# Out projection: order of the Winograd operand loads, grouping of the last row pairs, and the layer-norm statistics of the final row blocks

A Trainium2 kernel in Tile, reviewed for correctness before it was run.

## The reference

~~~python
import jax, jax.numpy as jnp
from jax import lax
import numpy as np
D_MODEL = 1024
BATCH = 1
SEQ = 1024
DEPTH = 1
MLA_HEADS = 4
QK_NOPE_DIM = 128
QK_ROPE_DIM = 64
QK_DIM = QK_NOPE_DIM + QK_ROPE_DIM
V_HEAD_DIM = 128
Q_LORA_RANK = 512
KV_LORA_RANK = 256
MLA_WIDTH = MLA_HEADS * V_HEAD_DIM
ROPE_THETA = 10000.0
Q_BLOCK = 128
POOL_WINDOWS = (2, 4, 8, 16)
POOL_GROUPS = len(POOL_WINDOWS)
POOL_WIDTH = D_MODEL - MLA_WIDTH
POOL_GROUP_DIM = POOL_WIDTH // POOL_GROUPS
MIX_WIDTH = MLA_WIDTH + POOL_WIDTH
IN_SPLITS = (Q_LORA_RANK, KV_LORA_RANK, QK_ROPE_DIM, MLA_WIDTH, POOL_WIDTH, POOL_WIDTH)
IN_WIDTH = sum(IN_SPLITS)
RMS_EPS = 1e-6
LN_EPS = 1e-5
kernel_name = "hybrid_mla_multiscale_pool_deepnorm"
def rms_norm(x, g):
    xf = x.astype(jnp.float32)
    inv = lax.rsqrt(jnp.mean(xf * xf, axis=-1, keepdims=True) + RMS_EPS)
    return (xf * inv).astype(x.dtype) * g
def layer_norm(x, g, b):
    xf = x.astype(jnp.float32)
    mu = jnp.mean(xf, axis=-1, keepdims=True)
    var = jnp.mean(jnp.square(xf - mu), axis=-1, keepdims=True)
    return ((xf - mu) * lax.rsqrt(var + LN_EPS)).astype(x.dtype) * g + b
def rope_cos_sin(positions, dtype):
    half = QK_ROPE_DIM // 2
    inv_freq = ROPE_THETA ** (-jnp.arange(half, dtype=jnp.float32) / half)
    ang = positions.astype(jnp.float32)[..., None] * inv_freq
    return jnp.cos(ang).astype(dtype), jnp.sin(ang).astype(dtype)
def apply_rope(t, cos, sin):
    t1, t2 = jnp.split(t, 2, axis=-1)
    return jnp.concatenate([t1 * cos - t2 * sin, t1 * sin + t2 * cos], axis=-1)
def mla_branch(x_q, x_kv, k_rope_raw, positions, q_norm_g, w_uq, kv_norm_g, w_ukv):
    B, S, _ = x_q.shape
    cos, sin = rope_cos_sin(positions, x_q.dtype)
    q = (rms_norm(x_q, q_norm_g) @ w_uq).reshape(B, S, MLA_HEADS, QK_DIM)
    q_nope, q_rope = q[..., :QK_NOPE_DIM], q[..., QK_NOPE_DIM:]
    q_rope = apply_rope(q_rope, cos[:, :, None, :], sin[:, :, None, :])
    kv = (rms_norm(x_kv, kv_norm_g) @ w_ukv).reshape(B, S, MLA_HEADS, QK_NOPE_DIM + V_HEAD_DIM)
    k_nope, v = kv[..., :QK_NOPE_DIM], kv[..., QK_NOPE_DIM:]
    k_rope = apply_rope(k_rope_raw, cos, sin)
    scale = QK_DIM ** -0.5
    nb = S // Q_BLOCK
    qn_b = q_nope.reshape(B, nb, Q_BLOCK, MLA_HEADS, QK_NOPE_DIM).transpose(1, 0, 2, 3, 4)
    qr_b = q_rope.reshape(B, nb, Q_BLOCK, MLA_HEADS, QK_ROPE_DIM).transpose(1, 0, 2, 3, 4)
    pos_b = positions.reshape(B, nb, Q_BLOCK).transpose(1, 0, 2)
    neg = jnp.finfo(jnp.float32).min
    def attend(args):
        qn, qr, pq = args
        s = (jnp.einsum('bqhd,bkhd->bhqk', qn, k_nope)
             + jnp.einsum('bqhr,bkr->bhqk', qr, k_rope)).astype(jnp.float32) * scale
        mask = pq[:, None, :, None] >= positions[:, None, None, :]
        p = jax.nn.softmax(jnp.where(mask, s, neg), axis=-1)
        return jnp.einsum('bhqk,bkhd->bqhd', p.astype(v.dtype), v)
    o = lax.map(attend, (qn_b, qr_b, pos_b))
    return o.transpose(1, 0, 2, 3, 4).reshape(B, S, MLA_WIDTH)
def pool_branch(u, pool_w, pool_scale):
    B, S, _ = u.shape
    uf = u.astype(jnp.float32).reshape(B, S, POOL_GROUPS, POOL_GROUP_DIM)
    cs = jnp.concatenate([jnp.zeros((B, 1, POOL_GROUPS, POOL_GROUP_DIM), jnp.float32),
                          jnp.cumsum(uf, axis=1)], axis=1)
    hi = jnp.arange(S) + 1
    means = []
    for g, w in enumerate(POOL_WINDOWS):
        lo = jnp.maximum(hi - w, 0)
        cnt = (hi - lo).astype(jnp.float32)[None, :, None]
        means.append((cs[:, hi, g] - cs[:, lo, g]) / cnt)
    pooled = jnp.stack(means, axis=2) - uf
    mixed = jnp.einsum('bsgc,gcd->bsgd', pooled.astype(u.dtype), pool_w)
    return mixed.reshape(B, S, POOL_WIDTH) * pool_scale
def setup_inputs(seed: int = 0) -> dict:
    key = jax.random.key(seed)
    ks = jax.random.split(key, 12)
    beta = (8.0 * DEPTH) ** -0.25
    nrm = jax.random.normal
    return {
        "x": nrm(ks[0], (BATCH, SEQ, D_MODEL), jnp.float32),
        "positions": jnp.broadcast_to(jnp.arange(SEQ, dtype=jnp.int32), (BATCH, SEQ)),
        "w_in": nrm(ks[1], (D_MODEL, IN_WIDTH), jnp.float32) * D_MODEL ** -0.5,
        "q_norm_g": 1.0 + 0.05 * nrm(ks[2], (Q_LORA_RANK,), jnp.float32),
        "w_uq": nrm(ks[3], (Q_LORA_RANK, MLA_HEADS * QK_DIM), jnp.float32) * Q_LORA_RANK ** -0.5,
        "kv_norm_g": 1.0 + 0.05 * nrm(ks[4], (KV_LORA_RANK,), jnp.float32),
        "w_ukv": nrm(ks[5], (KV_LORA_RANK, MLA_HEADS * (QK_NOPE_DIM + V_HEAD_DIM)), jnp.float32) * KV_LORA_RANK ** -0.5,
        "pool_w": nrm(ks[6], (POOL_GROUPS, POOL_GROUP_DIM, POOL_GROUP_DIM), jnp.float32) * POOL_GROUP_DIM ** -0.5,
        "pool_scale": 1.0 + 0.1 * nrm(ks[7], (POOL_WIDTH,), jnp.float32),
        "w_out": nrm(ks[8], (MIX_WIDTH, D_MODEL), jnp.float32) * (MIX_WIDTH ** -0.5) * beta,
        "ln_g": 1.0 + 0.05 * nrm(ks[9], (DEPTH, D_MODEL), jnp.float32),
        "ln_b": 0.02 * nrm(ks[10], (DEPTH, D_MODEL), jnp.float32),
    }
def reference(x, positions, w_in, q_norm_g, w_uq, kv_norm_g, w_ukv, pool_w, pool_scale, w_out, ln_g, ln_b):
    alpha = (2.0 * DEPTH) ** 0.25
    splits = [int(c) for c in np.cumsum(IN_SPLITS)[:-1]]
    for layer in range(DEPTH):
        h = x @ w_in
        x_q, x_kv, k_rope_raw, gate_a, u_pool, gate_b = jnp.split(h, splits, axis=-1)
        y_a = mla_branch(x_q, x_kv, k_rope_raw, positions, q_norm_g, w_uq, kv_norm_g, w_ukv) * jax.nn.silu(gate_a)
        y_b = pool_branch(u_pool, pool_w, pool_scale) * jax.nn.silu(gate_b)
        mix = jnp.concatenate([y_a, y_b], axis=-1) @ w_out
        x = layer_norm(alpha * x + mix, ln_g[layer], ln_b[layer])
    return x
_drawn_inputs = setup_inputs
def setup_inputs(seed=0):
    import zlib
    import numpy as np
    out = dict(_drawn_inputs(seed))
    spreads = {}
    factors = {'q_norm_g': 8.0, 'kv_norm_g': 8.0, 'pool_scale': 3.105, 'ln_b': 2.924}
    for name, (base, spread) in spreads.items():
        noise = np.random.default_rng([zlib.crc32(name.encode()), seed]).standard_normal(out[name].shape)
        drawn = base * np.exp(spread * noise) if base else spread * noise
        out[name] = __import__('jax').numpy.asarray(drawn.astype(out[name].dtype))
    for name, factor in factors.items():
        out[name] = (out[name] * factor).astype(out[name].dtype)
    return out
~~~

## The kernel before

This version passed the check below.

Parts that the change does not touch are left out, as marked.

~~~python
import heapq
from contextlib import ExitStack
from fractions import Fraction
import concourse.bass as bass
import concourse.tile as tile
from concourse import mybir
BF16 = mybir.dt.bfloat16
F32 = mybir.dt.float32
F32R = mybir.dt.float32r
I32 = mybir.dt.int32
AF = mybir.ActivationFunctionType
ALU = mybir.AluOpType
AX = mybir.AxisListType
P = 128
S = 1024
KD = 8
NH = 4
NB = S // P
SCALE = 192.0 ** -0.5
ALPHA = 2.0 ** 0.25
RMS_EPS = 1e-6
LN_EPS = 1e-5
NEG = -(2.0 ** 120)
PI = 3.14159265358979
WINDOWS = (2, 4, 8, 16)
N_BIG = 41
N_F32 = 13
LOADED = 18300.0
SCRATCH = 1024
UNIT_ORDER = (2, 3, 4, 0, 6, 5, 1, 7)
SIDE_AT = (9, 12, 16, 28, 20, 22, 25, 29)
WO_AT = (2, 3, 4, 5)
TAIL = (0, 320, 512, 768, 1024)
LAG = 3
PS_KINDS = {
# ... lines 36 to 40 left out
C_ID, C_ONE, C_INV, C_CNT, C_HALF, C_END = 0, 128, 256, 257, 272, 280
C_MASK, C_ALL = 280, 408
# ... lines 43 to 64 left out
class Planner:
    ENGINES = ("tensor", "vector", "scalar", "gpsimd", "sync")
    LAT = {
# ... lines 68 to 76 left out
    def tile(self, pool, kind, count, shape, dt):
        names = self.pools.setdefault(kind, (count, []))[1]
        k = len(names)
        if self.plan is None:
            tag = f"plan{shape[1]}" if kind in PS_KINDS else kind
            t = pool.tile(shape, dt, tag=tag, bufs=1, name=f"{kind}_{k}")
        elif kind in PS_KINDS:
            b = PS_KINDS[kind][1][self.plan["slot"][kind, k]]
            t = pool.tile([P, 2, 512] if b < 2 else [P, 512], dt, tag=f"place{b}", bufs=1, name=f"{kind}_{k}")
# ... lines 86 to 89 left out
        else:
            t = pool.tile(shape, dt, tag=f"{kind}_{self.plan['slot'][kind, k]}", bufs=1, name=f"{kind}_{k}")
# ... lines 92 to 172 left out
    def schedule(self, t0):
# ... lines 174 to 223 left out
        for _ in ops:
# ... lines 225 to 257 left out
            for q in follow[o.i]:
# ... lines 259 to 264 left out
                if not q.open:
                    waiting[q.eng].append(q)
        return {
            "end": max(o.end for o in ops),
# ... lines 269 to 271 left out
    def issue(self):
        last = {}
        for _, o in sorted(zip(self.plan["start"], self.ops), key=lambda x: (x[0], x[1].i)):
            fn, args, kw = o.call
            ins = fn(*args, **kw).ins
            if o.eng in last:
                self.tc.add_manual_dep(
# ... lines 279 to 283 left out
class Acc:
    def __init__(self, tiles):
# ... lines 286 to 290 left out
        self.banks = [(self.bank(n), slice(n * 512, n * 512 + 512)) for n in range(2)]
    def bank(self, n):
        return self.tiles[0][:, n, :] if len(self.tiles) == 1 else self.tiles[n]
class Layer:
    def __init__(self, ctx, tc, d, out, plans):
        self.tc, self.nc, self.d, self.out, self.plans = tc, tc.nc, d, out, plans
        c = ctx.enter_context(tc.tile_pool(name="const", bufs=1))
        man = ctx.enter_context(tc.tile_pool(name="man", bufs=1))
        self.cst = c.tile([P, C_END], F32, name="cst")
        self.prm = c.tile([P, 10], F32, name="prm")
        self.pp = c.tile([93, 2, 11], I32, name="pp")
        self.cmp = c.tile([93, 11], F32, name="cmp")
        self.viol = c.tile([93, 1], F32, name="viol")
        self.flag = c.tile([1, 1], I32, name="flag")
        self.warm = c.tile([P, 256], BF16, name="warm")
        self.one = c.tile([93, 1], F32, name="one")
        self.maskf = c.tile([P, 128], F32, name="maskf")
        self.small = c.tile([P, 96], F32, name="small")
        self.stats = c.tile([P, 36], F32, name="stats")
        self.ones_r = c.tile([P, 128], F32R, name="ones_r")
        self.r_parts = c.tile([P, 8], F32R, name="r_parts")
        self.lohi = c.tile([P, 2, 8], F32, name="lohi")
        self.m = [man.tile([P, S], F32, name=f"m{i}") for i in range(N_F32)]
        dram = ctx.enter_context(tc.tile_pool(name="spill", bufs=1, space=bass.MemoryType.DRAM))
        self.silu_d = [dram.tile([P, S], F32, name=f"silu_d{i}") for i in range(4)]
        self.trig_d = dram.tile([32, 2, S], F32, name="trig_d")
        self.wt_d = [dram.tile([P, 4 * 512], F32, name=f"wt_d{i}") for i in range(4)]
        self.yb_d = [dram.tile([P, S], F32, name=f"yb_d{i}") for i in range(4)]
# ... lines 319 to 324 left out
    def start(self):
# ... lines 326 to 339 left out
        with self.tc.tile_pool(name="psf", bufs=1, space=bass.MemoryType.PSUM) as pf:
            wu = pf.tile([P, 256], F32, name="warmup")
            for _ in range(12):
                nc.tensor.matmul(wu, self.warm[:, 0:128], self.warm, start=True, stop=True)
            ps = pf.tile([1, 1], F32, name="psflag")
            nc.tensor.matmul(ps, self.viol, self.one, start=True, stop=True)
            for _ in range(3):
                nc.tensor.matmul(wu, self.warm[:, 0:128], self.warm, start=True, stop=True)
            nc.vector.tensor_copy(self.flag, ps)
        return nc.values_load(self.flag[0:1, 0:1], min_val=0, max_val=1023)
# ... lines 350 to 355 left out
    def add(self, o, a, b):
        self.E.vector.tensor_tensor(out=o, in0=a, in1=b, op=ALU.add)
    def low(self, lo, src, hi, pool=False):
        eng = self.E.gpsimd if pool else self.E.vector
        eng.tensor_tensor(out=lo, in0=src, in1=hi.bitcast(F32), op=ALU.subtract)
    def split(self, h, l, src, pool=False):
        self.E.scalar.copy(h, src)
        self.low(l, src, h, pool)
# ... lines 364 to 367 left out
    def T(self, dt=F32R):
        return self.E.tile(self.big, "b", N_BIG, [P, S], dt)
    def F(self):
        return self.E.tile(None if self.plans else self.big, "f", N_F32, [P, S], F32)
    def acc(self):
        if self.stage == 1:
            return Acc([self.E.tile(self.ps, "x2", 1, [P, 2, 512], F32)])
        self.n_acc += 1
        if self.n_acc % 2:
            return Acc([self.E.tile(self.ps, "ap"[self.stage // 2] + "2", 2, [P, 2, 512], F32)])
        return Acc([self.bank(), self.bank()])
    def bank(self):
        kind = ("a1", "x1", "p1", "o1")[self.stage]
        return self.E.tile(self.ps, kind, len(PS_KINDS[kind][1]), [P, 512], F32)
    def mm(self, acc, w, x, nk, wk):
        for k in range(nk):
            for s, (a, b) in enumerate(((w[0], x[0][k]), (w[0], x[1][k]), (w[1], x[0][k]))):
                for n in range(2):
                    self.E.tensor.matmul(
                        acc.bank(n), a[:, wk(k)], b[:, n * 512 : n * 512 + 512],
                        start=(k == 0 and s == 0), stop=(k == nk - 1 and s == 2),
                    )
    def run(self, ctx, full):
# ... lines 391 to 393 left out
        self.big = ctx.enter_context(tc.tile_pool(name=f"big_{tag}", bufs=1))
        self.ps = ctx.enter_context(tc.tile_pool(name=f"ps_{tag}", bufs=1, space=bass.MemoryType.PSUM))
# ... lines 396 to 404 left out
        for k in range(KD):
            E.avail[m[k].tensor.name] = [(0, 1024, 5600.0 + 1720.0 * k)]
            E.avail.setdefault(m[8 + k // 3].tensor.name, []).append(
                ((k % 3) * 320, (k % 3) * 320 + 320, 4700.0 if k < 2 else 4600.0 + 1720.0 * k)
            )
# ... lines 410 to 420 left out
    PAIRS = (("a2", "a3"), ("u0", "g0"), ("u1", "g1"), ("u2", "g2"), ("u3", "g3"), ("q0", "q1"), ("q2", "q3"), ("kv0", "kv1"))
    W_IN = [n for p in PAIRS for n in p]
# ... lines 423 to 430 left out
    def load_pair(self, i):
        if i < len(self.PAIRS):
            self.raw[i] = [self.load(self.d["w_in"][self.W_IN.index(n)]) for n in self.PAIRS[i]]
    def prepare(self, i):
        if i >= len(self.PAIRS):
            return
        ra, rb = self.raw.pop(i)
        lo, hi = slice(0, 512), slice(512, 1024)
        h1, l1 = self.T(), self.T()
        self.split(h1, l1, ra)
# ... lines 441 to 451 left out
        self.left[i] = {
            "a11": (h1[:, lo], l1[:, lo]), "a12": (h1[:, hi], l1[:, hi]), "a22": (t[:, lo], t[:, hi]),
            "s1": (h2[:, lo], l2[:, lo]), "s2": (h2[:, hi], l2[:, hi]),
            "s3": (h3[:, lo], l3[:, lo]), "s4": (h3[:, hi], l3[:, hi]),
        }
    def multiply(self, i):
        E, left, right = self.E, self.left.pop(i), self.right
        def product(bank, a, b, first=True):
            for k in range(4):
                for s, (p, q) in enumerate(((0, 0), (0, 1), (1, 0))):
                    E.tensor.matmul(
                        bank, left[a][p][:, k * 128 : k * 128 + 128], right[b][k][q],
                        start=(first and k == 0 and s == 0), stop=(k == 3 and s == 2), skip_group_check=not first,
                    )
        c1, c2, t1, t2 = (self.F() for _ in range(4))
        lo, hi = slice(0, 512), slice(512, 1024)
        x, v = self.bank(), self.bank()
        product(x, "a11", "b11")
        E.scalar.copy(t1[:, lo], x)
        product(v, "a12", "b21")
        self.add(c1[:, lo], v, t1[:, lo])
        if i == 0:
            y = self.bank()
            product(y, "s4", "b22")
            E.scalar.copy(c1[:, hi], y)
        product(x, "s2", "t2", False)
        E.scalar.copy(t1[:, hi], x)
        if i == 0:
            self.add(t1[:, hi], t1[:, hi], c1[:, hi])
        y = self.bank()
        product(y, "s1", "t1")
        E.scalar.copy(t2[:, lo], y)
        product(x, "s3", "t3", False)
        E.scalar.copy(t2[:, hi], x)
        self.add(c2[:, hi], t2[:, hi], t2[:, lo])
        v = self.bank()
        product(v, "a22", "t4")
        self.sub(c2[:, lo], t2[:, hi], v)
        if i == 0:
            self.add(c1[:, hi], t2[:, lo], t1[:, hi])
            return c1, c2
        product(y, "s4", "b22", False)
        self.add(c1[:, hi], y, t1[:, hi])
        return c1, c2
    def right_sums(self):
        lo, hi = slice(0, 512), slice(512, 1024)
        m, right = self.m, self.right
        def put(name, j, raw):
# ... lines 500 to 502 left out
        for j in range(2):
            r1, r2, r3 = self.F(), self.F(), self.F()
            for i, c in enumerate((lo, hi)):
                a, b = m[2 * j + i], m[4 + 2 * j + i]
                self.sub(r1[:, c], a[:, hi], a[:, lo])
                self.sub(r2[:, c], b[:, hi], r1[:, c])
                self.sub(r3[:, c], b[:, hi], a[:, hi])
            put("t2", j, r2)
            put("t1", j, r1)
            put("t3", j, r3)
            for i, c in enumerate((lo, hi)):
                self.sub(r2[:, c], r2[:, c], m[4 + 2 * j + i][:, lo])
            put("t4", j, r2)
    def gate_a(self):
        E, m = self.E, self.m
        accs = [self.acc() for _ in range(3)]
        for _ in range(3):
            E.tensor.matmul(accs[1].bank(1)[:, 0:256], self.warm[:, 0:128], self.warm, start=True, stop=True)
        self.xs = []
        for k in range(KD):
# ... lines 523 to 526 left out
            if k < 4:
                c = slice((k % 2) * 512, (k % 2) * 512 + 512)
                self.xs.append([(h[:, c], l[:, c]) for h, l in halves])
            else:
                self.xs.append([tuple(x[:, n * 512 : n * 512 + 512] for x in t) for n in range(2)])
            w = self.T()
            raw, wh, wl = self.w_first(k), w[:, 0:320], w[:, 384:640]
            narrow = w[:, 256:384]
            if k == 0:
                E.vector.tensor_copy(wh, raw)
                for n, (h, l) in enumerate(self.xs[k]):
                    E.scalar.copy(h, m[k][:, n * 512 : n * 512 + 512])
                self.low(self.xs[k][0][1], m[k][:, 0:512], self.xs[k][0][0])
# ... lines 540 to 542 left out
            else:
                E.scalar.copy(wh, raw)
                if k < 4:
                    for n, (h, l) in enumerate(self.xs[k]):
                        E.scalar.copy(h, m[k][:, n * 512 : n * 512 + 512])
                    self.low(wl, raw[:, 0:256], wh[:, 0:256])
                    self.low(narrow[:, 64:128], raw[:, 256:320], narrow[:, 0:64])
                    for n, (h, l) in enumerate(self.xs[k]):
                        self.low(l, m[k][:, n * 512 : n * 512 + 512], h)
                else:
# ... lines 553 to 555 left out
            def mm(j, s, n):
# ... lines 557 to 560 left out
                E.tensor.matmul(
                    accs[j].bank(n), a, self.xs[k][n][x],
                    start=(k == 0 and s == 0), stop=(k == KD - 1 and s == last),
                )
# ... lines 565 to 573 left out
        self.right = {
            "b11": [xs[k][0] for k in range(4)], "b21": [xs[k][0] for k in range(4, 8)],
            "b22": [xs[k][1] for k in range(4, 8)],
        }
        E.vector.tensor_copy(self.ones_r, self.ones)
# ... lines 579 to 591 left out
    def tables(self):
        E = self.E
# ... lines 594 to 606 left out
        self.low(al, ang, ah)
        first = True
        for c in INV_2PI:
            for a in (ah.bitcast(F32), al.bitcast(F32)):
# ... lines 611 to 614 left out
                if not first:
                    self.add(turns, turns, fr)
                first = False
        sc = self.sc = pi[:, 512:1024]
        for off, o in ((0.0, 0), (0.25, 256)):
# ... lines 620 to 624 left out
    def spread(self):
        E = self.E
# ... lines 627 to 629 left out
        self.sin4, self.cos4 = self.F(), self.F()
        for i, t in enumerate((self.sin4, self.cos4)):
            E.sync.dma_start(t, self.trig_d[:, i, :].unsqueeze(0).to_broadcast([4, 32, S]))
    def rstd(self, squares, inv_n, dst, mult=None):
# ... lines 634 to 636 left out
        acc = self.acc()
        for i, t in enumerate((h, l)):
            for n in range(2):
                E.tensor.matmul(
                    acc.bank(n), self.ones_r, t[:, n * 512 : n * 512 + 512], start=(i == 0), stop=(i == 1)
                )
        for f, c in acc.parts:
# ... lines 644 to 666 left out
    def kv_norm_b(self):
        E, acc = self.E, self.acc()
        for i, t in enumerate(self.diag):
            for n in range(2):
                E.tensor.matmul(
                    acc.bank(n), self.ones_r, t[:, n * 512 : n * 512 + 512], start=(i == 0), stop=(i == 1)
                )
        self.ck = ([], [])
        for t in range(2):
# ... lines 676 to 681 left out
            self.split(h, l, raw)
            self.ck[0].append(h)
            self.ck[1].append(l)
    def k_rope(self):
        kt, ka, kb = self.kt, self.F(), self.F()
# ... lines 687 to 716 left out
    def pool_mix(self, g):
        acc = self.acc()
        h, l = self.pooled[g]
        self.mm(acc, self.wpool, ([h], [l]), 1, lambda k: slice(g * 128, g * 128 + 128))
        y = self.silu_b.pop(g)
        for f, c in acc.parts:
# ... lines 723 to 726 left out
    def split_queries(self):
# ... lines 728 to 730 left out
        for j in range(4):
            h, l = self.T(), self.T()
            self.cq[0].append(h)
            self.cq[1].append(l)
            g, raw = prm[:, j : j + 1], self.q_raw[j]
            E.scalar.activation(h, raw, AF.Identity, scale=g)
# ... lines 737 to 742 left out
    def in_projection(self):
        E = self.E
# ... lines 745 to 750 left out
        self.split(*self.wpool, self.load(self.d["pool_w"]))
        for i, (n, _) in enumerate(self.PAIRS):
            self.load_pair(i + 2)
            self.prepare(i + 1)
# ... lines 755 to 782 left out
    def up_projections(self):
        E = self.E
        w = {0: self.load_split(self.d["w_uq"][1])}
        self.q, self.k = [], []
        def uq(acc, w, j):
            o = (j % 2) * 512
            self.mm(acc, w, self.cq, 4, lambda k: slice(o + k * 128, o + k * 128 + 128))
        def head(h):
            acc = self.acc()
            uq(acc, w[h // 2], h)
            self.q.append((self.T(), self.T()))
            self.split_acc(*self.q[h], acc)
        w[1] = self.load_split(self.d["w_uq"][2])
# ... lines 796 to 799 left out
        self.kv_norm_b()
        t1, t2 = self.acc(), self.acc()
        uq(t1, w_r, 0)
        uq(t2, w_r, 1)
        ra, rb, rc, rd = (self.F() for _ in range(4))
        cos4, sin4 = self.cos4, self.sin4
        for f, c in t1.parts:
            self.mul(ra[:, c], f, cos4[:, c])
            self.mul(rc[:, c], f, sin4[:, c])
        for f, c in t2.parts:
            self.mul(rb[:, c], f, sin4[:, c])
            self.mul(rd[:, c], f, cos4[:, c])
# ... lines 812 to 814 left out
        for r in (ra, rc):
            parts.append((self.T(), self.T()))
            self.split(*parts[-1], r)
        self.k_rope()
        w_uk = self.load_split(self.d["w_uk"])
        self.qs = [self.T() for _ in range(NH)]
        for h in range(NH):
            for i, t in enumerate((parts[0][0], parts[1][0], parts[0][1], parts[1][1])):
                E.sync.dma_start(
                    self.qs[h][32 * i : 32 * i + 32, :].bitcast(F32), t[32 * h : 32 * h + 32, :].bitcast(F32)
# ... lines 825 to 830 left out
        for h in range(NH):
            acc = self.acc()
            self.mm(acc, w_uk, self.ck, 2, lambda k: slice(h * 256 + k * 128, h * 256 + k * 128 + 128))
            self.k.append((self.T(), self.T()))
            self.split_acc(*self.k[h], acc)
        self.v = [(self.T(), self.T()) for _ in range(NH)]
# ... lines 837 to 839 left out
    def v_tile(self, t):
        E, acc = self.E, self.acc()
        w = self.w_uv
        for n in range(2):
            s0 = (2 * t + n) * 128
            for k in range(2):
                for s, (a, b) in enumerate(((0, 0), (0, 1), (1, 0))):
                    E.tensor.matmul(
                        acc.bank(n), self.ck[a][k][:, s0 : s0 + 128], w[b][:, k * 512 : k * 512 + 512],
                        start=(k == 0 and s == 0), stop=(k == 1 and s == 2),
                    )
        jobs = []
        for p, (f, _) in enumerate(acc.parts):
            nb = f.shape[1] // 512
            fv = f.rearrange("p (a b) -> p a b", a=nb)
            for h in range(NH):
                c = slice(t * 256 + p * 128, t * 256 + p * 128 + nb * 128)
                dh, dl = (x[:, c].rearrange("p (a b) -> p a b", a=nb) for x in self.v[h])
                jobs.append((dl, fv[:, :, h * 128 : h * 128 + 128], dh))
        for dl, f, dh in jobs:
            E.scalar.copy(dh, f)
        for dl, f, dh in jobs:
            self.low(dl, f, dh)
    def attention(self):
# ... lines 864 to 870 left out
        if full:
# ... lines 872 to 875 left out
            pc = E.tile(self.big, "pc", 1, [P, 3, 8], I32)
# ... lines 877 to 883 left out
        def scores(t):
# ... lines 885 to 887 left out
            W = max(nk // chunks, 256)
            if chunks == 1:
                ps = self.bank().rearrange("p (a b) -> p a b", a=1)
            else:
                ps = E.tile(self.ps, "p2", 2, [P, 2, 512], F32)
            (qh, ql), (kh, kl), qs = self.q[h], self.k[h], self.qs[h]
            for c in range(chunks):
                steps = ((qh, kh), (qh, kl), (ql, kh), (qs, kkh), (qs, kkl))
                for s, (a, b) in enumerate(steps):
                    E.tensor.matmul(
                        ps[:, c, :W], a[:, i * 128 : i * 128 + 128], b[:, c * W : c * W + W], start=(s == 0), stop=(s == 4)
                    )
            state[t] = (ps[:, :, : nk // chunks], chunks, nk)
        def softmax(t):
            h, i = units[t]
            src, chunks, nk = state[t]
            c4 = slice(t % 4, t % 4 + 1)
            if full:
                E.vector.scalar_tensor_tensor(
# ... lines 907 to 916 left out
            E.vector.tensor_reduce(
                out=nmax[:, c4], in_=src, axis=AX.X if chunks == 1 else AX.XY, op=ALU.max, negate=True
            )
            E.vector.tensor_scalar(
# ... lines 921 to 927 left out
        def normalize(t):
            nk, c4, pr = state[t][2], slice(t % 4, t % 4 + 1), prs[t]
            E.vector.reciprocal(out=rinv[:, c4], in_=rsum[:, c4])
            E.gpsimd.tensor_scalar(
                out=pr[:, :nk], in0=pr[:, :nk], scalar1=rinv[:, c4], scalar2=1.0, op0=ALU.mult, op1=ALU.mult
            )
        def transposes(t):
# ... lines 935 to 939 left out
            for c in range((nb + 3) // 4):
                n = min(4, nb - 4 * c)
                ps = self.bank().rearrange("p (j c) -> p j c", j=4)
                for j in range(n):
                    b = (4 * c + j) * 128
                    E.tensor.transpose(out=ps[:, j, :], in_=pr[:, b : b + 128], identity=self.ident)
                for j in range(0, n, KT):
# ... lines 947 to 951 left out
                    E.scalar.copy(hv, ps[:, j : j + w, :])
                    lows.append((lv, ps[:, j : j + w, :], hv))
            if not full and q == 2:
                for x in self.pt_tile(pt, (h, g, 2 * g + 1)):
                    E.gpsimd.memset(x[:, 512 + 256 : 512 + 384].bitcast(F32), 0.0)
            return lows
        def pv(h, g):
            ps = self.bank()[:, : GQ * 128]
            nb = NB if full else 4 * g + 4
            vh, vl = self.v[h]
            for j in range(nb):
                q0 = 0 if full else min(max(j - 4 * g, 0), 2) * 128
                k0 = slice((j % KT) * GQ * 128 + q0, (j % KT + 1) * GQ * 128)
                ph_, pl_ = pt[h, g, j // KT]
                v0 = slice(j * 128, j * 128 + 128)
                for s, (a, b) in enumerate(((vh, ph_), (vl, ph_), (vh, pl_))):
                    E.tensor.matmul(
                        ps[:, q0:], a[:, v0], b[:, k0], start=(j == 0 and s == 0), stop=(j == nb - 1 and s == 2)
# ... lines 970 to 978 left out
            hv, lv = (x[:, g * n : g * n + n, :] for x in self.left["a11", h])
            self.split(hv, lv, self.blocks(y, 0), pool=True)
        side = {}
        if not full:
            side = {}
            for t, job in zip(SIDE_AT, [(self.yb_split, g) for g in range(4)] + [(self.wo_first, k) for k in range(4)]):
                side.setdefault(t, []).append(job)
        N = len(units)
        scores(0)
# ... lines 988 to 996 left out
        for t in range(2, N + lag + 1):
# ... lines 998 to 1010 left out
            if 0 <= t - lag < N:
                h, i = units[t - lag]
                seen.add((h, i))
                if all((h, i // GQ * GQ + q) in seen for q in range(GQ)):
                    pend.append((h, i // GQ))
            while full and pend:
                pv(*pend.pop(0))
            for job, a in side.get(t, []):
                job(a, pool=True)
        while pend:
            pv(*pend.pop(0))
        if full:
            for g in range(4):
                self.yb_split(g)
                self.wo_first(g)
    def pt_tile(self, pt, key):
        if key not in pt:
            pt[key] = (self.T(), self.T())
        return pt[key]
    @staticmethod
    def blocks(t, odd):
        return t.rearrange("p (q t c) -> p t q c", t=2, c=128)[:, odd]
    def out_sums(self, k):
        lo, hi = slice(0, 512), slice(512, 1024)
        a, b = self.load(self.d["w_out"][k]), self.load(self.d["w_out"][k + 4])
        r, s = self.F(), self.F()
        self.sub(r[:, lo], a[:, hi], a[:, lo])
        self.sub(r[:, hi], b[:, hi], r[:, lo])
        self.sub(s[:, lo], b[:, hi], a[:, hi])
        self.sub(s[:, hi], r[:, hi], b[:, lo])
        self.E.sync.dma_start(self.wt_d[k][:, 0:1024], r)
        self.E.sync.dma_start(self.wt_d[k][:, 1024:2048], s)
    def yb_split(self, g, pool=False):
        y = self.load(self.yb_d[g])
        h, l = self.T(), self.T()
        self.split(h, l, y, pool)
        for i, name in enumerate(("a12", "a22")):
            self.left[name, g] = (self.blocks(h, i), self.blocks(l, i))
    def right_part(self, k, names, raw, pool=False):
        w, t = self.d["w_out"], self.wt_d[k]
        src = {"b11": w[k][:, 0:512], "b21": w[k + 4][:, 0:512], "b22": w[k + 4][:, 512:1024]}
        src.update({f"t{i + 1}": t[:, i * 512 : i * 512 + 512] for i in range(4)})
        for i, name in enumerate(names):
            c = slice(i * 512, i * 512 + 512)
            self.E.sync.dma_start(raw[:, c], src[name])
        if pool:
            h, l = self.T(), self.T()
            self.split(h, l, raw, True)
        for i, name in enumerate(names):
            c = slice(i * 512, i * 512 + 512)
            if pool:
                self.right[name, k] = (h[:, c], l[:, c])
            else:
                x = self.T()
                self.right[name, k] = (x[:, 0:512], x[:, 512:1024])
                self.split(*self.right[name, k], raw[:, c])
    def wo_first(self, k, pool=False):
        self.right_part(k, ("b21", "b22"), self.F(), True)
    def left_sums(self, h):
        yb, ya = self.T(F32), self.silu_a[h]
        self.E.sync.dma_start(yb, self.yb_d[h])
        a11, a21, a12, a22 = self.blocks(ya, 0), self.blocks(ya, 1), self.blocks(yb, 0), self.blocks(yb, 1)
        views = []
        for _ in range(2):
            raw, hi, lo = self.T(F32), self.T(), self.T()
            views.append([
                [x[:, c : c + 512].rearrange("p (q c) -> p q c", c=128) for c in (0, 512)] for x in (raw, hi, lo)
            ] + [(hi, lo, raw)])
        (r1, r2), (s3, s4) = views[0][0], views[1][0]
        self.add(r1, a21, a22)
        self.sub(r2, r1, a11)
        self.split(*views[0][3])
        self.sub(s3, a11, a21)
        self.sub(s4, a12, r2)
        self.split(*views[1][3])
        for i, v in enumerate(views):
            for j in range(2):
                self.left[f"s{2 * i + j + 1}", h] = (v[1][j], v[2][j])
    def product(self, bank, a, b, p, first=True, cols=slice(0, 512)):
        for k in range(4):
            for s, (i, j) in enumerate(((0, 0), (0, 1), (1, 0))):
                self.E.tensor.matmul(
                    bank[:, cols], self.left[a, k][i][:, p, :], self.right[b, k][j][:, cols],
                    start=(first and k == 0 and s == 0), stop=(k == 3 and s == 2), skip_group_check=not first,
                )
    def bn(self, s, i, c):
        self.E.vector.bn_stats(out=self.stats[:, 18 * (s % 2) + 6 * i : 18 * (s % 2) + 6 * i + 6], in_=self.z[s][:, c])
    def norm(self, s, n, tail=False):
        E, small, ln_g, ln_b = self.E, self.small, self.ln_g, self.ln_b
        z = self.z.pop(s)
        b0 = 48 + 16 * (s % 2)
        mv, rs = small[:, b0 : b0 + 2], small[:, b0 + 2 : b0 + 3]
        if n:
            E.vector.bn_aggr(out=mv, in_=self.stats[:, 18 * (s % 2) : 18 * (s % 2) + 6 * n])
            E.vector.tensor_scalar(out=rs, in0=mv[:, 1:2], scalar1=LN_EPS, scalar2=None, op0=ALU.add)
        else:
            t, neg, total = self.T(F32), small[:, b0 + 3 : b0 + 4], small[:, b0 + 4 : b0 + 6]
            E.scalar.activation(t, z, AF.Identity, accum_out=total[:, 0:1])
            E.vector.tensor_scalar(out=mv[:, 0:1], in0=total[:, 0:1], scalar1=1.0 / 1024, scalar2=None, op0=ALU.mult)
            E.vector.tensor_scalar(out=neg, in0=total[:, 0:1], scalar1=-1.0 / 1024, scalar2=None, op0=ALU.mult)
            E.scalar.activation(t, z, AF.Square, bias=neg, accum_out=total[:, 1:2])
            E.vector.tensor_scalar(
                out=rs, in0=total[:, 1:2], scalar1=1.0 / 1024, scalar2=LN_EPS, op0=ALU.mult, op1=ALU.add
            )
        E.gpsimd.tensor_tensor(out=rs, in0=rs, in1=self.half[:, 0:1], op=ALU.pow)
        def center(c):
            E.vector.scalar_tensor_tensor(
                out=z[:, c], in0=z[:, c], scalar=mv[:, 0:1], in1=ln_g[:, c], op0=ALU.subtract, op1=ALU.mult
            )
        def scale(c, pool=False):
            if pool:
                E.scalar.activation(z[:, c], z[:, c], AF.Identity, scale=rs)
                E.gpsimd.tensor_tensor(out=z[:, c], in0=z[:, c], in1=ln_b[:, c], op=ALU.add)
            else:
                E.vector.scalar_tensor_tensor(
                    out=z[:, c], in0=z[:, c], scalar=rs, in1=ln_b[:, c], op0=ALU.mult, op1=ALU.add
                )
            E.sync.dma_start(self.out[s * 128 : s * 128 + 128, c], z[:, c])
        if not tail:
            center(slice(0, 1024))
            scale(slice(0, 1024))
            return
        cs = [slice(a, b) for a, b in zip(TAIL, TAIL[1:])]
        center(cs[0])
        scale(cs[0], True)
        center(cs[1])
        for c, c_next in zip(cs[1:], cs[2:] + [None]):
            scale(c)
            if c_next:
                center(c_next)
    def out_projection(self):
        E = self.E
        lo, hi = slice(0, 512), slice(512, 1024)
        self.ln_g, self.ln_b = self.F(), self.F()
        self.z = {}
        def residual(s, c, f, op):
            z = self.z[s][:, c]
            E.vector.scalar_tensor_tensor(out=z, in0=z, scalar=ALPHA, in1=f, op0=ALU.mult, op1=op)
        for k in range(4):
            self.right_part(k, ("t4", "b11"), self.T(F32))
        for a, b, odd, op in (("a12", "b21", 0, ALU.add), ("a22", "t4", 1, ALU.subtract)):
            for p in (0, 2):
                ps = E.tile(self.ps, "p2", 2, [P, 2, 512], F32)
                for q in (p, p + 1):
                    s = 2 * q + odd
                    self.z[s] = self.load(self.d["x"][s * 128 : s * 128 + 128, :])
                    if s == 6:
                        continue
                    self.product(ps[:, q - p, :], a, b, q)
                    residual(s, lo, ps[:, q - p, :], op)
        self.stage = 3
        x = []
        for p in range(4):
            x.append(self.bank())
            self.product(x[p], "a11", "b11", p)
            if p < 3:
                self.add(self.z[2 * p][:, lo], x[p], self.z[2 * p][:, lo])
            else:
                residual(6, lo, x[p], ALU.add)
        for h in range(NH):
            self.left_sums(h)
        for names in (("t2", "t1"), ("t3",)):
            for k in range(4):
                self.right_part(k, names, self.T(F32))
        E.sync.dma_start(self.ln_g, self.d["ln"][0:1, :].partition_broadcast(128))
        E.sync.dma_start(self.ln_b, self.d["ln"][1:2, :].partition_broadcast(128))
        for p in range(4):
            e, o = 2 * p, 2 * p + 1
            self.product(x[p], "s2", "t2", p, False)
            residual(e, hi, x[p], ALU.add)
            y = self.bank()
            self.product(y, "s1", "t1", p)
            residual(o, hi, y, ALU.add)
            self.product(x[p], "s3", "t3", p, False)
            for c in (lo, hi):
                self.add(self.z[o][:, c], x[p], self.z[o][:, c])
            if p:
                self.norm(o - 2, 0)
                self.norm(e - 2, 0)
            self.product(y, "s4", "b22", p, False)
            self.add(self.z[e][:, hi], y, self.z[e][:, hi])
        self.bn(6, 0, hi)
        self.norm(7, 0)
        y = self.bank()
        for i, c in enumerate((slice(0, 256), slice(256, 512))):
            self.product(y, "a12", "b21", 3, True, c)
            self.add(self.z[6][:, c], y[:, c], self.z[6][:, c])
            self.bn(6, i + 1, c)
        self.norm(6, 3, tail=True)
def plan(parts, full):
    tc, d, out = parts
    tc.__enter__()
    layer = Layer(ExitStack(), tc, d, out, None)
    layer.run(ExitStack(), full)
    return layer.plan
def program(tc, d, out, build, mode="both"):
    plans = {full: plan(build(), full) for full in (False, True) if mode == "both" or full == (mode == "full")}
    with ExitStack() as ctx:
        layer = Layer(ctx, tc, d, out, plans)
        drops = layer.start()
        if mode != "both":
            with ExitStack() as c:
                layer.run(c, mode == "full")
            return
        with tc.If(drops < 1) as rising:
            with ExitStack() as c:
                layer.run(c, False)
        with rising.Else():
            with ExitStack() as c:
                layer.run(c, True)
def constants():
    import jax.numpy as jnp
    import numpy as np
    c = np.zeros((P, C_ALL), np.float32)
    c[:, C_ID : C_ID + 128] = np.eye(P)
    c[:, C_ONE : C_ONE + 128] = 1.0
    freq = np.asarray(10000.0 ** (-jnp.arange(32, dtype=jnp.float32) / 32))
    c[:, C_INV] = np.tile(freq, 4)
    c[:, C_CNT : C_CNT + 15] = 1.0 / np.arange(1, 16)
    c[:, C_HALF : C_HALF + 8] = -0.5
    c[:, C_MASK : C_MASK + 128] = np.where(np.arange(P)[:, None] >= np.arange(P)[None, :], 0.0, NEG)
    return c
def layouts(inp):
    import numpy as np
    A = {k: np.asarray(v) for k, v in inp.items()}
    C = np.ascontiguousarray
    x = A["x"][0]
    pos = A["positions"]
    w = A["w_in"]
    def blocks(w, k):
        return w.reshape(k, P, -1).transpose(1, 0, 2).reshape(P, -1)
    base = {"q": 0, "kv": 512, "a": 832, "u": 1344, "g": 1856}
    tiles = []
    for n in Layer.W_IN:
        c0 = base[n.rstrip("0123")] + 128 * int(n[-1])
        tiles.append(blocks(w[:, c0 : c0 + 128], KD))
    uq = A["w_uq"].reshape(512, NH, 192)
    t1 = uq[:, :, 128:160].reshape(512, 128)
    t2 = uq[:, :, 160:192].reshape(512, 128)
    uqt = [blocks(t, 4) for t in [t1, t2] + [uq[:, h, :128] for h in range(NH)]]
    ukv = A["w_ukv"].reshape(256, NH, 256)
    p = pos[0]
# ... lines 1253 to 1270 left out
def kernel(**inputs):
# ... lines 1272 to 1276 left out
    def build():
        nc = _bacc.Bacc("TRN2", target_bir_lowering=False, num_devices=1, dynamic_dma_scratch_size=SCRATCH)
        d = {
            k: nc.dram_tensor(k, v.shape, _mybir.dt.from_np(v.dtype), kind="ExternalInput").ap()
            for k, v in arrays.items()
        }
        out = nc.dram_tensor("out", (S, 1024), F32, kind="ExternalOutput").ap()
# ... lines 1284 to 1290 left out
~~~

## The change

The change moves `t4` into the operand loads done during attention and fetches `b22` late. All `a12`·`b21` and `a22`·`t4` products can then finish early and free their SBUF tiles. The last two row pairs are processed together, so that the tensor engine has independent products while vector and scalar work finishes the earlier rows. Blocks 4 and 6 take their layer-norm statistics through `bn_stats` as their halves complete. The final `s4`·`b22` product is cut into two column pieces to shorten the tail.

~~~diff
--- before.py
+++ after.py
@@ -1064,9 +1064,9 @@
                 x = self.T()
                 self.right[name, k] = (x[:, 0:512], x[:, 512:1024])
                 self.split(*self.right[name, k], raw[:, c])
     def wo_first(self, k, pool=False):
-        self.right_part(k, ("b21", "b22"), self.F(), True)
+        self.right_part(k, ("b21", "t4"), self.F(), True)
     def left_sums(self, h):
         yb, ya = self.T(F32), self.silu_a[h]
         self.E.sync.dma_start(yb, self.yb_d[h])
         a11, a21, a12, a22 = self.blocks(ya, 0), self.blocks(ya, 1), self.blocks(yb, 0), self.blocks(yb, 1)
@@ -1146,57 +1146,62 @@
         def residual(s, c, f, op):
             z = self.z[s][:, c]
             E.vector.scalar_tensor_tensor(out=z, in0=z, scalar=ALPHA, in1=f, op0=ALU.mult, op1=op)
         for k in range(4):
-            self.right_part(k, ("t4", "b11"), self.T(F32))
+            self.right_part(k, ("b11", "t2"), self.T(F32))
         for a, b, odd, op in (("a12", "b21", 0, ALU.add), ("a22", "t4", 1, ALU.subtract)):
             for p in (0, 2):
                 ps = E.tile(self.ps, "p2", 2, [P, 2, 512], F32)
                 for q in (p, p + 1):
                     s = 2 * q + odd
                     self.z[s] = self.load(self.d["x"][s * 128 : s * 128 + 128, :])
-                    if s == 6:
-                        continue
                     self.product(ps[:, q - p, :], a, b, q)
                     residual(s, lo, ps[:, q - p, :], op)
         self.stage = 3
         x = []
         for p in range(4):
             x.append(self.bank())
             self.product(x[p], "a11", "b11", p)
-            if p < 3:
-                self.add(self.z[2 * p][:, lo], x[p], self.z[2 * p][:, lo])
-            else:
-                residual(6, lo, x[p], ALU.add)
+            self.add(self.z[2 * p][:, lo], x[p], self.z[2 * p][:, lo])
         for h in range(NH):
             self.left_sums(h)
-        for names in (("t2", "t1"), ("t3",)):
+        for names in (("t1", "t3"), ("b22",)):
             for k in range(4):
                 self.right_part(k, names, self.T(F32))
         E.sync.dma_start(self.ln_g, self.d["ln"][0:1, :].partition_broadcast(128))
         E.sync.dma_start(self.ln_b, self.d["ln"][1:2, :].partition_broadcast(128))
-        for p in range(4):
-            e, o = 2 * p, 2 * p + 1
-            self.product(x[p], "s2", "t2", p, False)
-            residual(e, hi, x[p], ALU.add)
-            y = self.bank()
-            self.product(y, "s1", "t1", p)
-            residual(o, hi, y, ALU.add)
-            self.product(x[p], "s3", "t3", p, False)
-            for c in (lo, hi):
-                self.add(self.z[o][:, c], x[p], self.z[o][:, c])
-            if p:
-                self.norm(o - 2, 0)
-                self.norm(e - 2, 0)
-            self.product(y, "s4", "b22", p, False)
-            self.add(self.z[e][:, hi], y, self.z[e][:, hi])
-        self.bn(6, 0, hi)
-        self.norm(7, 0)
-        y = self.bank()
-        for i, c in enumerate((slice(0, 256), slice(256, 512))):
-            self.product(y, "a12", "b21", 3, True, c)
-            self.add(self.z[6][:, c], y[:, c], self.z[6][:, c])
-            self.bn(6, i + 1, c)
+        y, late = {}, []
+        for pairs in ((0,), (1,), (2, 3)):
+            for p in pairs:
+                self.product(x[p], "s2", "t2", p, False)
+                residual(2 * p, hi, x[p], ALU.add)
+            for p in pairs:
+                y[p] = self.bank()
+                self.product(y[p], "s1", "t1", p)
+                residual(2 * p + 1, hi, y[p], ALU.add)
+            for s in late:
+                self.norm(s, 0)
+            late = []
+            for p in pairs:
+                self.product(x[p], "s3", "t3", p, False)
+                for c in (lo, hi):
+                    self.add(self.z[2 * p + 1][:, c], x[p], self.z[2 * p + 1][:, c])
+                late.append(2 * p + 1)
+            if len(pairs) > 1:
+                self.bn(4, 0, lo)
+                self.bn(6, 0, lo)
+                self.norm(5, 0)
+            for p in pairs:
+                s = 2 * p
+                for i, c in enumerate((hi,) if p < 3 else (slice(512, 768), slice(768, 1024))):
+                    self.product(y[p], "s4", "b22", p, False, slice(c.start - 512, c.stop - 512))
+                    self.add(self.z[s][:, c], y[p][:, c.start - 512 : c.stop - 512], self.z[s][:, c])
+                    if p > 1:
+                        self.bn(s, i + 1, c)
+                late.append(s)
+                if p == 2:
+                    self.norm(7, 0)
+                    self.norm(4, 2)
         self.norm(6, 3, tail=True)
 def plan(parts, full):
     tc, d, out = parts
     tc.__enter__()
~~~

## The check

The check is the build for the chip, then a run in the instruction-level simulator with its race detector on. The run must end, and the outputs must be finite and agree with the reference within bounds. The ways it can end:

A. it passes
B. a data race: two accesses to the same memory (SBUF, PSUM or DRAM) that nothing orders, a PSUM bank conflict among them
C. a semaphore race: a wait that different increments can meet, or an increment or clear that is not ordered with a wait and can change what the wait sees
D. deadlock or hang: instructions wait on each other for ever, whether the build finds the cycle, the simulator stops, or the run times out
E. NaN or inf turns up in an output or on the way
F. wrong values: finite, but they differ from the reference by more than the check allows
G. a read of memory that was never written or still holds another tile's data, or an access out of bounds
H. the build refuses the kernel: no space, an operand or instruction that the hardware rules do not allow, or a check of the builder such as low-precision accumulation
I. the chip stops the program with an error

## The review, before the run

**Algebra.** `out_sums` stores T1 to T4 in `wt_d` at columns 0, 512, 1024 and 1536, and `right_part` reads `t4` at 1536. The even low half gets P2 then P1. The odd low half gets −P4 then U3. The even high half gets U2 then P5+P3, and the odd high half gets P5 then U3. Every block still gets all its terms, and the residual is applied once per half. Removing the special case for `s == 6` is consistent, because block 6 now gets P2 early and the tail no longer adds it.

**Operand lookup.** `("t4", k)` and `("b21", k)` come from `wo_first` as `(h[:, c], l[:, c])`. `b11`, `t2`, `t1`, `t3` and `b22` come from the non-pool branch. Every key is set before a product uses it. `t4` is now read from DRAM earlier. The `out_sums` call sites are elided, but `WO_AT` looks like the early projection pairs, and `wt_d` is a tracked DRAM tile.

**SBUF slots.** `wo_first` still takes 8 `b` tiles and `yb_split` 8. Both sets now die after the first products. At the pair loop the live operands are 16 (left sums) + 4 (`t2`) + 8 (`t1`, `t3`) + 4 (`b22`) = 32, against `N_BIG = 41`. The former order needed `yb` and `b21` to the end, so pressure falls. At the pair loop `F` use is unchanged: eight `z` blocks plus `ln_g` and `ln_b`, under 13.

**PSUM.** Four `x` banks and `y[0]` make five, the same peak as before. For `(2, 3)` the set is `x[2]`, `x[3]`, `y[2]`, `y[3]`, with older banks released without needing them. The split `s4` product uses `first=False`, so no start flag clears the bank after `s1`·`t1`, and both column pieces accumulate properly. The vector read of one half and the matmul into the other half of that bank are ordered by bank tracking, as in the former tail.

**Tile lifetime of z.** `norm` pops blocks 1, 0, 3, 2, 5, 7, 4, 6, each once and after its last add.

**Statistics buffer.** This is the place that deserves the least trust. `bn` writes `self.stats[:, 18 * (s % 2) + 6 * i : ...]`, so the region depends only on the parity of `s`. Formerly only block 6 used it. Now blocks 4 and 6 both do, and both are even.

Program order in the last trip is:
- `self.bn(4, 0, lo)` writes columns 0–5.
- `self.bn(6, 0, lo)` writes columns 0–5 again, before anything has read them.
- `self.bn(s, i + 1, c)` with `s = 4` writes columns 6–11.
- `self.norm(4, 2)` runs `bn_aggr` over columns 0–11.

The aggregate for block 4 therefore joins the low half of block 6 with the high half of block 4. Dependency tracking orders the two writes but cannot keep the first value. Block 6 itself is right: its later records land after `norm(4, 2)` has read, and its slot 0 survives.

**Size of the error.** Two independent 512-element halves differ in variance by about 0.0625·√2 ≈ 9 percent. The aggregated variance is then off by about 4 percent and the reciprocal deviation by about 2 percent. The half means differ by about 0.06σ, which shifts the mean by about 0.03σ. Rows 512–639 are therefore wrong by a few percent of σ, with larger outliers. A kernel that splits every operand into high and low fp32r parts is presumably held to a far tighter bound. The values stay finite, since the aggregate is a plausible mean and a positive variance.

**Other checks.** `bn_stats` widths are 512 or 256, as before. `small` is shared by parity, but each `norm` writes it before reading, and the accesses are tracked. No semaphore is written by hand.

Chances: A 0.06, B 0.01, C 0.01, D 0.02, E 0.01, F 0.85, G 0.01, H 0.02, I 0.01

Forecast: F

## The result

The version gave wrong values.

~~~text
output 0 (1, 1024, 1024): relative error 2.471e-02 (under 2e-2 is asked for); farthest at (0, 537, 303): -2.2148780822753906 for -2.8637311458587646
~~~

## The repair

A later version passed the same check. Against the failing version:

~~~diff
--- before.py
+++ after.py
@@ -1084,55 +1084,64 @@
         self.sub(s4, a12, r2)
         self.split(*views[1][3])
         for i, v in enumerate(views):
             for j in range(2):
                 self.left[f"s{2 * i + j + 1}", h] = (v[1][j], v[2][j])
     def product(self, bank, a, b, p, first=True, cols=slice(0, 512)):
         for k in range(4):
             for s, (i, j) in enumerate(((0, 0), (0, 1), (1, 0))):
                 self.E.tensor.matmul(
-                    bank[:, cols], self.left[a, k][i][:, p, :], self.right[b, k][j][:, cols],
+                    bank, self.left[a, k][i][:, p, :], self.right[b, k][j][:, cols],
                     start=(first and k == 0 and s == 0), stop=(k == 3 and s == 2), skip_group_check=not first,
                 )
     def bn(self, s, i, c):
-        self.E.vector.bn_stats(out=self.stats[:, 18 * (s % 2) + 6 * i : 18 * (s % 2) + 6 * i + 6], in_=self.z[s][:, c])
-    def norm(self, s, n, tail=False):
+        self.E.vector.bn_stats(out=self.stats_of(s)[:, 6 * i : 6 * i + 6], in_=self.z[s][:, c])
+    def stats_of(self, s):
+        return self.stats[:, 18 * (s // 2 % 2) : 18 * (s // 2 % 2) + 18]
+    def norm(self, s, n, how="vector"):
         E, small, ln_g, ln_b = self.E, self.small, self.ln_g, self.ln_b
         z = self.z.pop(s)
-        b0 = 48 + 16 * (s % 2)
-        mv, rs = small[:, b0 : b0 + 2], small[:, b0 + 2 : b0 + 3]
+        b0 = 48 + 8 * (s % 4)
+        mv, rs, neg = small[:, b0 : b0 + 2], small[:, b0 + 2 : b0 + 3], small[:, b0 + 3 : b0 + 4]
         if n:
-            E.vector.bn_aggr(out=mv, in_=self.stats[:, 18 * (s % 2) : 18 * (s % 2) + 6 * n])
+            E.vector.bn_aggr(out=mv, in_=self.stats_of(s)[:, : 6 * n])
             E.vector.tensor_scalar(out=rs, in0=mv[:, 1:2], scalar1=LN_EPS, scalar2=None, op0=ALU.add)
         else:
-            t, neg, total = self.T(F32), small[:, b0 + 3 : b0 + 4], small[:, b0 + 4 : b0 + 6]
+            t, total = self.T(F32), small[:, b0 + 4 : b0 + 6]
             E.scalar.activation(t, z, AF.Identity, accum_out=total[:, 0:1])
-            E.vector.tensor_scalar(out=mv[:, 0:1], in0=total[:, 0:1], scalar1=1.0 / 1024, scalar2=None, op0=ALU.mult)
             E.vector.tensor_scalar(out=neg, in0=total[:, 0:1], scalar1=-1.0 / 1024, scalar2=None, op0=ALU.mult)
             E.scalar.activation(t, z, AF.Square, bias=neg, accum_out=total[:, 1:2])
             E.vector.tensor_scalar(
                 out=rs, in0=total[:, 1:2], scalar1=1.0 / 1024, scalar2=LN_EPS, op0=ALU.mult, op1=ALU.add
             )
         E.gpsimd.tensor_tensor(out=rs, in0=rs, in1=self.half[:, 0:1], op=ALU.pow)
+        if how == "gpsimd":
+            E.vector.tensor_scalar(out=neg, in0=neg, scalar1=rs, scalar2=None, op0=ALU.mult)
+            for c in (slice(0, 512), slice(512, 1024)):
+                E.scalar.activation(z[:, c], z[:, c], AF.Identity, bias=neg, scale=rs)
+                E.gpsimd.tensor_tensor(out=z[:, c], in0=z[:, c], in1=ln_g[:, c], op=ALU.mult)
+                E.gpsimd.tensor_tensor(out=z[:, c], in0=z[:, c], in1=ln_b[:, c], op=ALU.add)
+                E.sync.dma_start(self.out[s * 128 : s * 128 + 128, c], z[:, c])
+            return
         def center(c):
             E.vector.scalar_tensor_tensor(
                 out=z[:, c], in0=z[:, c], scalar=mv[:, 0:1], in1=ln_g[:, c], op0=ALU.subtract, op1=ALU.mult
             )
         def scale(c, pool=False):
             if pool:
                 E.scalar.activation(z[:, c], z[:, c], AF.Identity, scale=rs)
                 E.gpsimd.tensor_tensor(out=z[:, c], in0=z[:, c], in1=ln_b[:, c], op=ALU.add)
             else:
                 E.vector.scalar_tensor_tensor(
                     out=z[:, c], in0=z[:, c], scalar=rs, in1=ln_b[:, c], op0=ALU.mult, op1=ALU.add
                 )
             E.sync.dma_start(self.out[s * 128 : s * 128 + 128, c], z[:, c])
-        if not tail:
+        if how == "vector":
             center(slice(0, 1024))
             scale(slice(0, 1024))
             return
         cs = [slice(a, b) for a, b in zip(TAIL, TAIL[1:])]
         center(cs[0])
         scale(cs[0], True)
         center(cs[1])
         for c, c_next in zip(cs[1:], cs[2:] + [None]):
             scale(c)
@@ -1163,51 +1172,54 @@
             self.product(x[p], "a11", "b11", p)
             self.add(self.z[2 * p][:, lo], x[p], self.z[2 * p][:, lo])
         for h in range(NH):
             self.left_sums(h)
         for names in (("t1", "t3"), ("b22",)):
             for k in range(4):
                 self.right_part(k, names, self.T(F32))
         E.sync.dma_start(self.ln_g, self.d["ln"][0:1, :].partition_broadcast(128))
         E.sync.dma_start(self.ln_b, self.d["ln"][1:2, :].partition_broadcast(128))
-        y, late = {}, []
-        for pairs in ((0,), (1,), (2, 3)):
-            for p in pairs:
-                self.product(x[p], "s2", "t2", p, False)
-                residual(2 * p, hi, x[p], ALU.add)
-            for p in pairs:
-                y[p] = self.bank()
-                self.product(y[p], "s1", "t1", p)
-                residual(2 * p + 1, hi, y[p], ALU.add)
-            for s in late:
-                self.norm(s, 0)
-            late = []
-            for p in pairs:
-                self.product(x[p], "s3", "t3", p, False)
-                for c in (lo, hi):
-                    self.add(self.z[2 * p + 1][:, c], x[p], self.z[2 * p + 1][:, c])
-                late.append(2 * p + 1)
-            if len(pairs) > 1:
-                self.bn(4, 0, lo)
-                self.bn(6, 0, lo)
-                self.norm(5, 0)
-            for p in pairs:
-                s = 2 * p
-                for i, c in enumerate((hi,) if p < 3 else (slice(512, 768), slice(768, 1024))):
-                    self.product(y[p], "s4", "b22", p, False, slice(c.start - 512, c.stop - 512))
-                    self.add(self.z[s][:, c], y[p][:, c.start - 512 : c.stop - 512], self.z[s][:, c])
-                    if p > 1:
-                        self.bn(s, i + 1, c)
-                late.append(s)
-                if p == 2:
-                    self.norm(7, 0)
-                    self.norm(4, 2)
-        self.norm(6, 3, tail=True)
+        y = {}
+        for p in range(4):
+            e, o = 2 * p, 2 * p + 1
+            self.product(x[p], "s2", "t2", p, False)
+            residual(e, hi, x[p], ALU.add)
+            cs = [slice(0, 512)] if p < 3 else [slice(0, 256), slice(256, 512)]
+            y[p] = [(self.bank()[:, : c.stop - c.start], c) for c in cs]
+            for f, c in y[p]:
+                self.product(f, "s1", "t1", p, True, c)
+                residual(o, slice(512 + c.start, 512 + c.stop), f, ALU.add)
+            self.product(x[p], "s3", "t3", p, False)
+            for i, c in enumerate((lo, hi)):
+                self.add(self.z[o][:, c], x[p], self.z[o][:, c])
+                if p > 1:
+                    self.bn(o, i, c)
+            if p < 2:
+                self.norm(o, 0, "gpsimd")
+                self.last(p, y[p])
+                self.norm(e, 0, "gpsimd")
+            elif p == 2:
+                self.norm(5, 2)
+        self.bn(4, 0, lo)
+        self.last(2, y[2])
+        self.bn(4, 1, hi)
+        self.norm(7, 2)
+        self.norm(4, 2)
+        self.bn(6, 0, lo)
+        for i, (f, c) in enumerate(y[3]):
+            self.last(3, [(f, c)])
+            self.bn(6, i + 1, slice(512 + c.start, 512 + c.stop))
+        self.norm(6, 3, "tail")
+    def last(self, p, parts):
+        for f, c in parts:
+            self.product(f, "s4", "b22", p, False, c)
+            z = self.z[2 * p][:, 512 + c.start : 512 + c.stop]
+            self.add(z, f, z)
 def plan(parts, full):
     tc, d, out = parts
     tc.__enter__()
     layer = Layer(ExitStack(), tc, d, out, None)
     layer.run(ExitStack(), full)
     return layer.plan
 def program(tc, d, out, build, mode="both"):
     plans = {full: plan(build(), full) for full in (False, True) if mode == "both" or full == (mode == "full")}
     with ExitStack() as ctx:
~~~

## Which parts matter

Each of these was run through the same check:

- only the part of the repair at lines 1093 to 1093 (from `bank[:, cols], self.left[a, k][i][:, p, :], self.right[b, k][j][:, col`) of the failing version: was refused by the build ("AssertionError: matmul output free dimension mismatch: expected 256 (rhs free dimension), but got 512 /   line 1292, in kernel: program(tc, d, out, build) /   line 1222, in program: layer.run(c, False)")
- only the part of the repair at lines 1172 to 1204 (from `y, late = {}, []`) of the failing version: was refused by the build ("IndexError: slice (Some(256), Some(512), None) for dimension 1 is out of range [0, 256] for [128, 256] /   line 1212, in plan: layer.run(ExitStack(), full) /   line 416, in run: self.out_projection()")
- the repair without its part at lines 1093 to 1093 (from `bank[:, cols], self.left[a, k][i][:, p, :], self.right[b, k][j][:, col`) of the failing version: was refused by the build ("IndexError: slice (Some(256), Some(512), None) for dimension 1 is out of range [0, 256] for [128, 256] /   line 1221, in plan: layer.run(ExitStack(), full) /   line 416, in run: self.out_projection()")
- the repair without its part at lines 1116 to 1116 (from `def center(c):`) of the failing version: read memory that it had not written, or went out of bounds ("RuntimeError: Attempt to read data for sbuf tensor small_70 (id: 15) accessed memory that's uninitialized")

## Why

**Fault.** The layer-norm statistics of two row blocks share one scratch region while both are in use. `bn` chooses its region by the parity of the block alone:

`out=self.stats[:, 18 * (s % 2) + 6 * i : 18 * (s % 2) + 6 * i + 6]`

`norm` reads `self.stats[:, 18 * (s % 2) : 18 * (s % 2) + 6 * n]`. Before the change only block 6 called `bn`. The change adds block 4, which is also even.

In the trip with pairs `(2, 3)` the order in the code is:

1. `self.bn(4, 0, lo)` writes columns 0–5.
2. `self.bn(6, 0, lo)` writes columns 0–5 again, before any read.
3. `self.bn(s, i + 1, c)` with s = 4, i = 0 writes columns 6–11.
4. `self.norm(4, 2)` aggregates columns 0–11.

Block 4 is therefore normalised with the low-half record of block 6 and its own high-half record. Row 512 + p uses half of row 768 + p. Block 6 is unharmed: its record in slot 0 survives, and slots 1 and 2 are written after `self.norm(4, 2)`.

**The message.** Row 537 is 512 + 25, inside block 4. Its partner is row 793. The value −2.2149 for −2.8637 is a ratio of 0.773. If scale alone caused it, and the small `ln_b` is left aside, the aggregate variance was about 1.67 times the true one; a wrong mean may share in it.

The formula behind "relative error" is not shown. If it is an L2 ratio over the whole output, 0.02471 concentrated in one block of eight means about 0.02471·√8 ≈ 7 percent in those 128 rows.

**What the repair does.** Two of its parts bear on the fault:

- `stats_of` indexes by `s // 2 % 2`, so block 4 takes columns 0–17 and block 6 takes 18–35. Blocks 5 and 7 now also use `bn` and share those regions. `norm(5, 2)` comes before `bn(4, 0, lo)`, and `norm(7, 2)` before `bn(6, 0, lo)`.
- The new order puts `self.bn(6, 0, lo)` after `self.norm(4, 2)`. With that order the old parity index would also keep blocks 4 and 6 apart (not run).

By the code, either cures the lost record; neither merely quiets the check.

The rest has no part in the fault. This covers the `"gpsimd"` form of `norm`, the `b0` spacing in `small`, the two narrow banks of the last pair, and `bank` in place of `bank[:, cols]`.

**Runs of parts.** None isolates the statistics index. Three were refused by the build because the way `product` uses `bank` and the callers' narrow banks must change together. The run without the insertion at line 1116 lets `norm(..., "gpsimd")` fall through to `center`, which reads `mv[:, 0:1]`. The repair no longer writes that column when `n` is 0, hence the uninitialised read of `small_70`. These runs show dependence inside the repair, not the cause of the wrong values.

**Smallest repair, not run.** Replace `s % 2` by `s // 2 % 2` in `bn` and in the `bn_aggr` line of the failing version. Alternatively, move `self.bn(6, 0, lo)` directly after `self.norm(4, 2)`.

**Not settled.** Only the farthest element is printed, so no run shows that all errors lie in rows 512–639. The split of the error between mean and deviation is also open.

## On a chip

It would do the same harm on a chip: rows 512–639 would be normalised with partly foreign statistics, with no error raised, because the instructions themselves overwrite the record in the order they are written. This rests on the code; no run on a chip is shown.

## The review in hindsight

The review named the fault and the letter. The deciding step was to note that the region "depends only on the parity of `s`" and then to list the writes and the read of the last trip in order. That gave the affected rows, 512–639, and the reported row 537 lies among them.

The argument that the error would exceed the bound was weaker. The review assumed the two rows have equal variance ("Two independent 512-element halves differ in variance by about 0.0625·√2") and guessed at "a far tighter bound". The bound is 2e-2 and the measured error 2.471e-02.

Its own figures, 0.03σ in the mean and 2 percent in scale, combine to about 3.6 percent in the block. Under an L2 ratio over the whole output that is about 1.3 percent, which would have passed. The rows being mixed are different tokens, 256 apart. Nothing in the reference makes the variance of `mix` equal from row to row, and `setup_inputs` scales up `kv_norm_g` and `pool_scale`, which feed it. Counting that in would have given a sounder reason for a failure.

## What to carry to other kernels

When a change lets more items use a shared scratch region, list for each region every write and read between an item's first record and its aggregate, and check that no other item with the same index falls in between. An index such as `s % 2` gives all items of the same parity one region, so check whether they overlap in time. Ordering two writes does not keep the first value, and the result can be finite, plausible numbers; here the comparison with the reference caught them and the race detector reported nothing. When estimating the size of such an error, do not assume that the mixed rows have the same statistics.
